# A change to a kernel

A Trainium2 kernel in raw Bass. Each change is traced through the code before it is run; then its result is given, and at the end why.

## The inputs

From the reference program:

~~~python
D_MODEL = 1024
BATCH = 1
SEQ = 512
DEPTH = 2
GRID_W = 64
CTX_LEN = 256
N_MIXERS = 2
N_GLA_LAYERS = (DEPTH + 1) // 2
N_MLA_LAYERS = DEPTH // 2
EPS = 1e-6
GLA_HEADS = 4
GLA_DK = D_MODEL // 2 // GLA_HEADS
GLA_DV = D_MODEL // GLA_HEADS
GLA_GATE_RANK = 16
GLA_GATE_NORMALIZER = 16.0
GLA_CHUNK = 64
GLA_IN = 2 * GLA_HEADS * GLA_DK + 2 * GLA_HEADS * GLA_DV
MLA_HEADS = 8
MLA_NOPE = 128
MLA_ROPE = 64
MLA_QK = MLA_NOPE + MLA_ROPE
MLA_V = 128
MLA_Q_RANK = 384
MLA_KV_RANK = 256
MLA_DOWN = MLA_Q_RANK + MLA_KV_RANK + MLA_ROPE
ROPE_THETA = 10000.0
ROPE_FREQS = MLA_ROPE // 4
Q_BLOCK = 128
D_FF = 2816
CONV_W = 3
HEAD_DIM = 64
SWA_Q_HEADS = 8
SWA_KV_HEADS = 2
WINDOW = 128
BLOCK = 128
DIFF_HEADS = 4
DIFF_QK_DIM = 64
DIFF_V_DIM = 2 * DIFF_QK_DIM
D_FF_2 = ((8 * D_MODEL // 3 + 127) // 128) * 128
CONV_WIDTH = 3
NEG = -1e30
SWA_Q = SWA_Q_HEADS * HEAD_DIM
SWA_KV = SWA_KV_HEADS * HEAD_DIM
DIFF_Q = DIFF_HEADS * 2 * DIFF_QK_DIM
DIFF_V = DIFF_HEADS * DIFF_V_DIM
def setup_inputs(seed=0):
    out = dict(first_inputs(seed))
    for name, value in second_inputs(seed + 1).items():
        if name != "x":
            out[name + "_2"] = value
    return out
def setup_inputs(seed=0):
    import zlib
    import numpy as np
    out = dict(_drawn_inputs(seed))
    spreads = {}
    factors = {'gla_gate_b': 4.126,
     'gla_out_norm': 4.358,
     'mla_q_lora_norm': 8.0,
     'mla_kv_lora_norm': 3.168,
     'mla_q_norm': 8.0,
     'mla_k_norm': 8.0,
     'ffn_conv_b': 3.029,
     'qn_a_2': 8.0,
     'kn_a_2': 8.0,
     'sink_2': 8.0,
     'qn_b_2': 5.516,
     'kn_b_2': 5.922,
     'lk2_2': 4.175,
     'subln_2': 3.916,
     'g_ffn_2': 3.25,
     'conv_b_2': 4.673}
    for name, (base, spread) in spreads.items():
        noise = np.random.default_rng([zlib.crc32(name.encode()), seed]).standard_normal(out[name].shape)
        drawn = base * np.exp(spread * noise) if base else spread * noise
        out[name] = __import__('jax').numpy.asarray(drawn.astype(out[name].dtype))
    for name, factor in factors.items():
        out[name] = (out[name] * factor).astype(out[name].dtype)
    return out
~~~

## The kernel

This version passes the check below. Parts that the changes do not touch are left out, as marked.

~~~python
from contextlib import ExitStack
import numpy as np
import concourse.bass as bass
from concourse import mybir
F32 = mybir.dt.float32
F32R = mybir.dt.float32r
I32 = mybir.dt.int32
ALU = mybir.AluOpType
ACT = mybir.ActivationFunctionType
AX = mybir.AxisListType
P = 128
D = 1024
DT = D // P
NX, NC_ = 512, 256
NT = NX + NC_
# ... lines 16 to 19 left out
FIRST_RAW = 3
# ... lines 21 to 41 left out
C_ID, C_ONE, C_BLK, C_LAM, C_SEL, C_FIX = 0, 128, 256, 384, 390, 392
# ... lines 43 to 84 left out
        self.sems, self.n, self.passed = sems, {k: 0 for k in sems}, []
    def at(self, name, lag=0, on=None):
        v = self.n[name] - lag
        return (self.sems[on or name], v) if v > 0 else None
    def next(self, name, by=1):
        self.n[name] += by
        return self.at(name)
# ... lines 92 to 190 left out
def laid_out(g):
    x = np.concatenate([g["x"][0], g["ctx"][0]], axis=0)
    return {
# ... lines 194 to 197 left out
        "c_rows": np.ascontiguousarray(np.broadcast_to(np.concatenate([g["c"].reshape(-1), g["c_ctx"].reshape(-1)]), (P, 2048))),
# ... lines 199 to 221 left out
def build(nc, A, out):
    ctx = ExitStack()
    with ctx:
# ... lines 225 to 233 left out
        X = sb("X", [P, DT, NT])
        T = sb("temps", [P, 6, NT])
        SQSUM = sb("square_sum", [P, NT])
        CF = sb("fixed_constants", [P, C_FIX])
# ... lines 238 to 242 left out
        ST = sb("row_stats", [P, 64])
# ... lines 244 to 253 left out
        SINK = v_("sinks", 0, 16)
        ROWS = [k for k, _, _ in weight_tiles()]
# ... lines 256 to 269 left out
        PS = ctx.enter_context(nc.psum_tensor("psum", [P, 8, 512], F32))
# ... lines 271 to 303 left out
        def f_(start, size):
            return AF[:, start:start + size]
        def r_(start, size):
            return AR[:, start:start + size]
        def hi_of(nt):
            return lambda k, a=0, n=None: r_(k * nt + a, n or nt)
        def lo_of(nt):
            return lambda k, a=0, n=None: r_(8 * nt + k * nt + a, n or nt)
        ADA0 = 12288
        def ada_weights(k):
            return f_(ADA0 + k * 2048, 2048)
# ... lines 315 to 319 left out
        def ada_block(b):
            if b < MIX_BLOCKS:
                return f_(MIX0 + b % 4 * 1024, 1024)
            return ADA_IN[:, :] if b % 2 else f_(C_ROWS[1] + 2048, 1024)
# ... lines 324 to 329 left out
        def raw_rows(at, c_at, shift_at, mod, gain):
            return dict(part=lambda k, lo, s: r_(at(k, lo) + (0 if s is SEG_X else c_at), seg_n(s)),
                        row=lambda k, lo: lambda a, n: r_(at(k, lo) + a, n),
                        shift=lambda k, lo: r_(at(k, lo) + shift_at, 2),
                        mod=lambda k: MOD[:, mod + 2 * k:mod + 2 * k + 2] if c_at else MOD[:, mod + 2 * k:mod + 2 * k + 1].broadcast_to([P, 2]),
# ... lines 335 to 338 left out
        def later_rows(gain):
            return dict(part=lambda k, lo, s: r_(RAW0 + 8 * lo * NX + k * NX, NX), shift=None, gain=lambda k, s: gain(k))
        def raw_of(rows, lo):
            return lambda k, a, n: rows["row"](k, lo)(a, n)
        def wide_of(lo):
            return lambda k, a=0, n=NT: r_(NORMAL(8 * lo + k) + a, n)
# ... lines 345 to 353 left out
        def raw_shift(j):
            return ST[:, 48 + 2 * j:50 + 2 * j]
# ... lines 356 to 360 left out
        def halves(ap):
            return ap.rearrange("p (a b) -> p a b", a=2)
        RS = X[:, 0:2, NX:NT]
        SCALED = [ADA_IN[:, 0:NX], ADA_IN[:, NX:2 * NX]]
        QA0, KA0, VA0, QB0, KB0, VB0, PT2, E2 = 8192, 10240, 10752, 11264, 13312, 15360, 17408, 19456
        names = """setup_dma x_in0 x_in1 x_in2 x_in3 x_in4 x_in5 x_in6 x_in7 pc_dma w_in0 w_in1 w_in2 w_in3 w_in4 w_in5 ada_in0 ada_in1 ada_in2 ada_in3 ada_in4 ada_in5 ada_in6 ada_in7 rows_in rows_silu block_in0 block_in1 block_in2 block_in3 late_in0 late_in1 out_dma w2_dma
            vt_in ready act_own dve_own w_hi w_lo lin_done free_a free_v
            tr_done cs_made ada_done ada_turned rows_made mod_made res_sq sq_added sum_done rs_made t_made h_hi h_done
# ... lines 369 to 375 stand in the diff
            if kind == 1:
                return v_("conv_w", l * 132 + tap * 44 + part * FT + half * FH + i)
            return v_("conv_w2", l * 66 + tap * FT + half * FH + i)
        def bias_col(kind, l, part, half, i):
            if kind == 1:
                return v_("conv_b", l * 44 + part * FT + half * FH + i)
            return v_("conv_b2", l * 22 + half * FH + i)
# ... lines 383 to 415 left out
        LATENTS = ((3, NX, LC0, 384, CNQ0), (2, NT, LC0 + 3 * NX, 256, CN0), (1, NT, LC0 + 3 * NX + 2 * NT, 64, None))
        E1 = [T[:, 2 + n, :] for n in range(4)]
        KV_ROOT, KPE_ROOT, KPE_SQ = (f_(a, NT) for a in (6144, 9216, 8448))
        KV_BUFS = [X[:, 3 * t:3 * t + 3, NX:NT] for t in range(2)]
# ... lines 420 to 422 left out
        DOWN_RS = X[:, 0:3, NX:NT]
# ... lines 424 to 430 left out
        def value_rows(i):
            return f_(MV0 + i % 6 * D + i // 6 * NX, NX)
        def down_latent(m):
            return f_(LC0 + (m * NX if m < 3 else 3 * NX + (m - 3) * NT), NX if m < 3 else NT)
        def down_shift(m):
            return ST[:, 48 + 2 * m:50 + 2 * m]
        MLA_ROPES, ROPES, ROPE_LAG = 5, 13, 4
        MLA_TAILS = 20
        KPE_TURNED = f_(8448, NX)
        ROTATED = [ADA_IN[:, 0:NX], ADA_IN[:, NX:2 * NX]]
# ... lines 441 to 446 stand in the diff
            return max(0, q - 1), min(3, q + 1) - max(0, q - 1) + 1
        block = ctx.enter_context(nc.Block())
        const, weights = A["const"], A["weights"]
        NFIX = [C_FIX + i * PC for i in range(4)]
        @block.sync
        def _(sp):
            C = Counts(sems)
# ... lines 454 to 460 left out
            for k in range(DT):
                sp.dma_start(X[:, k, :], xt[:, k, :]).then_inc(*C.out(f"x_in{k}", 16))
# ... lines 463 to 476 left out
            sp.dma_start(f_(C_ROWS[0], 2048), A["c_rows"]).then_inc(*C.out("rows_in", 16))
# ... lines 478 to 482 left out
            for t in range(4, N_TILES):
# ... lines 484 to 487 left out
                if t == FFN_T[0] + 3:
                    sp.dma_start(f_(C_ROWS[1], 2048), A["c_rows"]).then_inc(*C.out("rows_in", 16))
# ... lines 490 to 496 left out
            for m in range(DT):
                sp.wait_ge(*C.next("free_v"))
                sp.dma_start(out[:, m * NX:(m + 1) * NX], X[:, m, 0:NX]).then_inc(*C.out("out_dma", 16))
# ... lines 500 to 530 left out
        def _(pe):
            C = Counts(sems)
            ident, ones, blk = CF[:, C_ID:C_ID + P], CF[:, C_ONE:C_ONE + P], CF[:, C_BLK:C_BLK + P]
            mm = pe.matmul
            def linear(n, segs, hi, lo, free, slots, ready=None, between=None, upper=0, inside=None, freed=None):
# ... lines 536 to 541 left out
                n_k = ROWS[tiles[0]]
                for k in range(n_k):
# ... lines 544 to 546 left out
                    for t in tiles:
                        if inside is not None and k == 0:
                            pe.wait_ge(sems["w_lo"], t + 1)
                        for a, (w, x) in enumerate(((w_hi(t), hi), (w_hi(t), lo), (w_lo(t), hi))):
                            for s, m in pieces(segs):
                                last = mm(lin_at(t, segs, slots, upper)[:, s:s + m], w[:, c], x(k, s, m),
                                          start=(k == 0 and a == 0), stop=(k == n_k - 1 and a == 2))
                        if k == n_k - 1:
# ... lines 555 to 559 left out
            def progress(name, n):
                base = C.n[name]
                C.n[name] += n
                return lambda k: (sems[name], base + k + 1)
# ... lines 564 to 674 left out
                def at(d, t):
                    return PS[:, d, t * P:(t + 1) * P] if t < 4 else PS[:, 2, d * 256 + (t - 4) * P:d * 256 + (t - 3) * P]
# ... lines 677 to 743 left out
            def ffn(segs, raw=False):
# ... lines 745 to 751 left out
                else:
# ... lines 753 to 757 left out
                    base = C.n["up_taken"]
                    C.n["up_taken"] += FIRST_RAW
                    for n, count in enumerate((0, 1, 2, 3) if segs is ALL else (0, 0, 3, 3)):
                        freed = (sems["up_taken"], base + count) if count else ()
# ... lines 762 to 767 left out
            class Tail:
                def __init__(self):
                    self.n = 0
                def stage2(self, spec, behind):
# ... lines 772 to 781 left out
                    else:
                        for t in range(width(spec["segs"]) // P):
                            last = pe.transpose(dst[:, t * P:(t + 1) * P], T[:, par, t * P:(t + 1) * P], ident)
# ... lines 785 to 817 left out
            def lin(n, s):
# ... lines 819 to 822 left out
                if s["latent"] == "q":
                    h2, l2 = (lambda k, a, m: r_(CNQ0 + k * NX + a, m)), (lambda k, a, m: r_(CNQ0 + 1536 + k * NX + a, m))
                else:
                    h2, l2 = (lambda k, a, m: r_(CN0 + k * NT + a, m)), (lambda k, a, m: r_(CN0 + 1536 + k * NT + a, m))
# ... lines 827 to 831 left out
            def value_row(i):
# ... lines 833 to 840 left out
                for k in range(2):
                    w = slice(k * NX, (k + 1) * NX)
                    rows_hi, rows_lo = r_(a + k * NT, P), r_(a + 1536 + k * NT, P)
# ... lines 844 to 852 left out
            first = C.n["nm_made"]
            def block_of(n):
                return 2 * (n // 8) + n % 2, n // 2 % 4
            def plain(n):
                h, q = block_of(n)
                if n >= 2:
                    pe.wait_ge(sems["e_made"], n - 1)
                for a, m in ((0, NX), (NX, NC_)):
                    mm(flat(2 + n % 2)[:, a:a + m], f_(QN0 + h * NX + q * P, P), f_(MK0 + h * NT + a, m), start=True, stop=False)
# ... lines 862 to 869 left out
            def turn(n):
                pe.wait_ge(sems["p_made"], n + 1)
                if n:
                    pe.wait_ge(sems["pt_made"], n)
                for t in range(6):
                    last = pe.transpose(flat(0)[:, t * P:(t + 1) * P], E1[n % 4][:, t * P:(t + 1) * P], ident)
                last.then_inc(*C.out("tp_done"))
            def values(n):
                h, q = block_of(n)
                pe.wait_ge(sems["pt_made"], n + 1)
                if q == 0 and h >= 2:
                    pe.wait_ge(sems["y_done"], h - 1)
# ... lines 882 to 884 left out
                if q == 3:
                    last.then_inc(*C.out("pv_done"))
# ... lines 887 to 908 left out
            for name in ("nm_made", "e_made", "p_made", "pt_made"):
                C.n[name] += 32
            residual(ONLY_X, hi_of(NX), lo_of(NX), progress("y_done", 8), 2, 4)
# ... lines 912 to 916 left out
            for l in range(2):
                def sums():
                    norm_sum(ONLY_X)
                    pe.wait_ge(*C.next("lam_in"))
                    mm(PS[:, 5, 0:2], ones, ST[:, 32:34], start=True, stop=True).then_inc(*C.out("lam_sum"))
                first, t0 = C.n["free_a"], C.n["lin_done"]
                tails, turns, normed = C.n["tail_sum"], MLA_ROPES + ROPES * l, MLA_NORMS + 13 * l
                base, fed = C.n["nm_made"], C.n["y_done"]
# ... lines 925 to 929 left out
                def tail(n):
# ... lines 931 to 935 left out
                    else:
                        for t in range(4):
                            last = pe.transpose(PS[:, 0, t * P:(t + 1) * P], T[:, n % 2, t * P:(t + 1) * P], ident)
                    last.then_inc(*C.out("tail_sum"))
                def scores(n):
# ... lines 941 to 943 left out
                    lo_k, n_k = window(q)
# ... lines 945 to 947 left out
                    else:
                        pe.wait_ge(sems["nm_made"], base + n)
                    for hf in range(2):
                        last = mm(PS[:, 4 + hf, 0:n_k * P],
                                  AF[64 * hf:64 * hf + 64, QA0 + j * NX + q * P:QA0 + j * NX + (q + 1) * P],
                                  AF[64 * hf:64 * hf + 64, KA0 + lo_k * P:KA0 + (lo_k + n_k) * P], start=True, stop=True)
                    last.then_inc(*C.out("sc_done"))
                def turn(n):
                    if not 0 <= n < 16:
# ... lines 957 to 963 stand in the diff
                        for t in range(n_k):
                            a = E2 + q * 1024 + hf * n_k * P + t * P
                            last = pe.transpose(PS[:, 6 + hf, t * P:(t + 1) * P], f_(a, P), ident)
                    last.then_inc(*C.out("tp_done"))
                def values(n):
                    if not 0 <= n < 16:
                        return
                    j, q = n // 4, n % 4
# ... lines 972 to 980 stand in the diff
                    last.then_inc(*C.out("pv_done"))
                wide = base + 16
                def wide_scores(n):
                    j, q = n // 4, n % 4
                    if q == 0:
                        pe.wait_ge(sems["rope_made"], turns + 10 + j)
                    if n == 0:
                        pe.wait_ge(sems["nm_made"], wide)
                    elif n == 1:
                        pe.wait_ge(sems["pt_made"], wide)
                    else:
                        pe.wait_ge(sems["e_made"], wide + n - 1)
# ... lines 993 to 999 left out
                    def at(k):
                        if n == 0 and k == 3:
                            sums()
                        if p is not None:
                            if k == 0:
                                scores(p)
                            if k == 2:
                                turn(p - 1)
                            if k == 4:
                                values(p - 2)
                                scores(p + 1)
                        if n == 17 and k == 3:
                            wide_scores(0)
                        if n and k == (3 if p is None else 5):
                            tail(n - 1)
                        if n == 17 and k == 6:
                            wide_scores(1)
                        if p is not None:
                            if k == 6:
                                turn(p)
                            if k == 7:
                                values(p - 1)
# ... lines 1022 to 1025 left out
                for name in ("nm_made", "e_made", "p_made", "pt_made"):
                    C.n[name] += 16
                base = C.n["nm_made"]
                def turn(n):
                    pe.wait_ge(sems["p_made"], base + n + 1)
                    if n:
                        pe.wait_ge(sems["pt_made"], base + n)
                    else:
                        taken_from(17)
                    for t in range(4):
                        last = pe.transpose(PS[:, 0, t * P:(t + 1) * P], f_(E2 + n % 4 * 1024 + t * P, P), ident)
                    last.then_inc(*C.out("tp_done"))
                def values(n):
                    j, q = n // 4, n % 4
                    pe.wait_ge(sems["pt_made"], base + n + 1)
                    if j and (j < 3 or q == 0):
                        pe.wait_ge(*C.at("sub_rs"))
                    elif j == 0:
                        pe.wait_ge(sems["y_done"], fed + 4)
# ... lines 1045 to 1047 left out
                    if q == 3:
                        last.then_inc(*C.out("pv_done"))
                def square_sum(j):
                    pe.wait_ge(*C.next("od_made"))
# ... lines 1052 to 1069 left out
                ready = progress("y_done", 4)
# ... lines 1071 to 1073 left out
                after = C.n["lin_done"]
                def last_block(k, t):
                    if k == 0 and t == after:
                        values(15)
                    if k == 0 and t == after + 2:
                        square_sum(3)
                for name in ("nm_made", "e_made", "p_made", "pt_made"):
                    C.n[name] += 16
                residual(ONLY_X, lambda k, a, n: hi2(k + 4, a, n), lambda k, a, n: lo2(k + 4, a, n), progress("y_done", 4), 3, 4, inside=last_block)
                ffn(ONLY_X, True)
        @block.scalar
        def _(act):
            C = Counts(sems)
            eps = CF[:, C_LAM + 5:C_LAM + 6]
            def step(out_, in_, func, signal, after=None, **kw):
                wait(act, after or C.before_last())
                act.activation(out_, in_, func, **kw).then_inc(*C.out(signal))
            def load_set(which):
                act.add_instruction(mybir.InstLoadActFuncSet(name=nc.get_next_instruction_name(), act_func_set_id=which))
            def inverse_root(dst, src, dim, signal):
                step(dst, src, ACT.Ln, "act_own", scale=1.0 / dim, bias=eps)
                step(dst, dst, ACT.Exp, signal, after=C.at("act_own"), scale=-0.5)
            def split_to(last):
                while C.n["w_hi"] <= min(last, N_TILES - 1):
                    t = C.n["w_hi"]
                    act.wait_ge(sems[f"w_in{t % N_IN}"], 16 * (t // N_IN + 1))
                    step(w_hi(t), raw(t), ACT.Copy, "w_hi")
# ... lines 1101 to 1107 left out
            def norm(segs, shift, dim=D, splits=((2, 2),)):
# ... lines 1109 to 1112 left out
                for after, n in splits:
                    if after < 0:
                        split_to(t + n)
                for k in range(DT):
                    act.wait_ge(*C.next("t_made"))
                    for s in segs:
                        step(r_(k * nt + s[0], seg_n(s)), T[:, (0, 1, 3)[k % 3], s[0]:s[1]], ACT.Identity,
                             "h_hi" if s is segs[-1] else "act_own", bias=shift(k, s))
                    for after, n in splits:
                        if after == k:
# ... lines 1123 to 1137 left out
            def factor():
                load_set(LN_EXP_SET)
                act.wait_ge(*C.next("sum_done"))
                inverse_root(RS, halves(PS[:, 4, :]), D, "rs_made")
            def raw_high(m, segs, rows):
                for s in segs:
                    step(rows["part"](m, 0, s), X[:, m, s[0]:s[1]], ACT.Identity,
                         "act_own" if rows["shift"] or s is not segs[-1] else "raw_hi", scale=rows["gain"](m, s), bias=v_("zero"))
                if rows["shift"]:
                    step(rows["shift"](m, 0), rows["mod"](m), ACT.Copy, "raw_hi")
# ... lines 1148 to 1172 left out
            def ffn_up(kind, l, half, segs):
                nt = width(segs)
                for i in range(FH):
                    raw = kind == 2
                    for part in range(2):
# ... lines 1178 to 1182 left out
                        if kind == 1 or part == 0:
# ... lines 1184 to 1197 left out
                            step(T[:, part, 0:nt], src, ACT.Identity, "u_made",
                                 after=C.at("act_own") if half == 0 and 2 * i + part < FIRST_RAW and kind == 1 else None,
# ... lines 1200 to 1225 left out
            def mod_shift(l, kind):
                base = l * 96 + (0 if kind == 0 else 24) * 2
# ... lines 1228 to 1303 left out
            def normed():
                step(ST[:, 8:8 + NTT], ST[:, 0:NTT], ACT.Ln, "act_own", after=C.at("sq_made"), scale=1.0 / 256, bias=eps)
                step(ST[:, 8:8 + NTT], ST[:, 8:8 + NTT], ACT.Exp, "act_own", after=C.at("act_own"), scale=-0.5)
                for t in range(NTT):
                    step(normed_piece(t), normed_piece(t), ACT.Identity, "on_made", after=C.at("act_own") if t == 0 else None,
                         scale=ST[:, 8 + t:9 + t])
# ... lines 1310 to 1342 left out
            def pipeline(specs, slots, latents):
                for n in range(len(specs) + 1):
                    latents(n)
                    if n < len(specs):
# ... lines 1347 to 1351 left out
                        else:
# ... lines 1353 to 1356 left out
                            step(T[:, 2 + par, 0:NX], src, ACT.Copy, "free_a")
# ... lines 1358 to 1368 left out
            def squares(m):
                n_t, nt, base, _, _ = LATENTS[m]
                wait(act, C.at("free_a"))
                for t in range(n_t):
                    step(KPE_SQ if m == 2 else T[:, t, 0:nt], f_(base + t * nt, nt), ACT.Square, "kpe_squared" if m == 2 else "lat_sq")
# ... lines 1374 to 1376 left out
            def latent_high(m):
                n_t, nt, _, _, dst = LATENTS[m]
                for t in range(n_t):
                    act.wait_ge(*C.next("t_made"))
                    if m:
                        step(thirds(r_(dst + t * nt, nt)), KV_BUFS[t], ACT.Copy, "h_hi")
                    else:
                        step(r_(dst + t * nt, nt), T[:, 3 if t % 2 == 0 else 5, 0:nt], ACT.Copy, "h_hi")
# ... lines 1385 to 1394 left out
            def value_row(i):
                act.wait_ge(*value_ready(i))
                step(value_rows(i), value_bank(i), ACT.Copy, "v_even")
# ... lines 1398 to 1414 left out
            SC = float(192) ** -0.5
            def exps(n):
                b = n % 2
                act.wait_ge(*C.next("nm_made"))
                step(E1[n % 4], flat(2 + b), ACT.Exp, "e_made", scale=SC,
                     bias=ST[:, 16 * b + 1:16 * b + 2], accum_out=ST[:, 16 * b + 2:16 * b + 3])
            def turned(n):
                act.wait_ge(*C.next("tp_done"))
                step(PT1[n % 4], flat(0), ACT.Copy, "pt_made")
            def outputs(h):
                act.wait_ge(*C.next("pv_done"))
                step(r_(h * NX, NX), PS[:, 2 + h % 2, :], ACT.Copy, "y_hi")
# ... lines 1427 to 1434 left out
            for p in range(18):
                for s in (2 * p, 2 * p + 1):
# ... lines 1437 to 1440 left out
                    if p > 4 and p % 4 == 1:
                        outputs(2 * (p // 4 - 1) + s % 2)
# ... lines 1443 to 1445 left out
            SC = 0.125
            for l in range(2):
# ... lines 1448 to 1452 left out
                def squared(n):
                    act.wait_ge(*C.next("raw_scaled"))
                    if n >= 2:
                        act.wait_ge(sems["tail_sum"], summed + n - 1)
                    step(T[:, n % 2, 0:NX], T[:, 2 + n % 2, 0:NX], ACT.Square if specs[n]["kind"] == "norm" else ACT.Copy, "free_a")
# ... lines 1458 to 1464 left out
                def exps(n):
# ... lines 1466 to 1468 left out
                    act.wait_ge(*C.next("nm_made"))
                    for hf in range(2):
                        e = f_(E2 + q * 1024 + hf * w, w)
                        step(e, e, ACT.Exp, "act_own", scale=SC, bias=ST[:, 16 * q + 4 + hf:16 * q + 5 + hf],
                             accum_out=ST[:, 16 * q + 8 + hf:16 * q + 9 + hf])
                    step(ST[:, 16 * q + 10:16 * q + 12], ST[:, 16 * q + 6:16 * q + 8], ACT.Exp, "e_made")
                def turned(n):
                    if not 0 <= n < 16:
                        return
# ... lines 1478 to 1486 stand in the diff
                    for c in range(2):
                        step(f_(E2 + q * 1024 + c * NX, NX), PS[:, 4 + 2 * (n % 2) + c, :], ACT.Exp,
# ... lines 1489 to 1498 stand in the diff
                    if p is not None:
                        turned(p - 1)
                        exps(p)
                        tail_root(n - 1)
# ... lines 1503 to 1508 stand in the diff
                outputs(3)
                C.n["tail_made"] += 18
                C.n["tail_sum"] += 18
                def turned(n):
                    act.wait_ge(*C.next("tp_done"))
                    step(PTB[:, :, n % 4 * P:(n % 4 + 1) * P], PS[:, 0, :].rearrange("p (t q) -> p t q", q=P),
                         ACT.Copy, "pt_made")
                def taken(j):
                    act.wait_ge(*C.next("pv_done"))
                    if j == 3:
                        step(T[:, 1, 0:NX], PS[:, 2, :], ACT.Square, "od_made")
                    step(T[:, 0, 0:NX], PS[:, 2, :], ACT.Copy, "act_own")
                    if j < 3:
                        step(T[:, 1, 0:NX], PS[:, 2, :], ACT.Square, "od_made")
# ... lines 1523 to 1525 left out
                def outputs(j):
                    act.wait_ge(*C.next("t_made"))
                    step(r_(j * NX + 4 * NX, NX), T[:, 3, 0:NX], ACT.Copy, "y_hi")
                for n in range(16):
# ... lines 1530 to 1539 left out
                    if n > 4 and n % 4 == 3:
                        outputs(n // 4 - 1)
                taken(3)
                rooted(3)
                outputs(3)
# ... lines 1545 to 1547 left out
        def _(dve):
            C = Counts(sems)
            def step(op, signal, *args, after=None, **kw):
                wait(dve, after or C.before_last())
                op(*args, **kw).then_inc(*C.out(signal))
            tt, stt, ts, cp = dve.tensor_tensor, dve.scalar_tensor_tensor, dve.tensor_scalar, dve.tensor_copy
            def split_to(last):
                while C.n["w_lo"] <= min(last, N_TILES - 1):
                    t = C.n["w_lo"]
                    dve.wait_ge(sems["w_hi"], t + 1)
                    step(tt, "w_lo", w_lo(t), raw(t), w_hi(t).bitcast(F32), ALU.subtract)
# ... lines 1559 to 1563 left out
            def up_norm(segs, gain, shift):
# ... lines 1565 to 1568 left out
                def scaled(k):
                    for s in segs:
                        step(stt, "t_made" if s is segs[-1] else "dve_own", T[:, (0, 1, 3)[k % 3], s[0]:s[1]], X[:, k, s[0]:s[1]],
                             gain(k, s), T[:, 2, s[0]:s[1]], ALU.mult, ALU.mult)
                def taken(j):
# ... lines 1574 to 1576 left out
                    step(tt, "up_taken", halves(raw_taken_to(segs, j)), halves(src[:, 0:nt]), halves(T[:, 2, 0:nt]), ALU.mult)
                scaled(0)
                for k in range(DT):
# ... lines 1580 to 1582 left out
                    for s in segs:
                        hi, lo = [wide_of(n)(k, s[0], seg_n(s)) if segs is ALL else (hi_of, lo_of)[n](NX)(k, s[0], seg_n(s)) for n in range(2)]
                        step(stt, "h_done" if s is segs[-1] else "dve_own", lo,
                             T[:, (0, 1, 3)[k % 3], s[0]:s[1]], shift(k, s), hi.bitcast(F32), ALU.add, ALU.subtract)
# ... lines 1587 to 1594 left out
            def raw_low(m, rows, segs):
                dve.wait_ge(*C.next("raw_hi"))
                for s in segs:
                    step(stt, "dve_own" if rows["shift"] or s is not segs[-1] else "raw_done", rows["part"](m, 1, s), X[:, m, s[0]:s[1]],
                         rows["gain"](m, s), rows["part"](m, 0, s).bitcast(F32), ALU.mult, ALU.subtract)
                if rows["shift"]:
                    step(tt, "raw_done", rows["shift"](m, 1), rows["mod"](m), rows["shift"](m, 0).bitcast(F32), ALU.subtract)
            def add_square(m, nt):
# ... lines 1603 to 1605 left out
                step(tt, "sq_added", SQSUM[:, 0:nt], SQSUM[:, 0:nt], T[:, 4 + m % 2, 0:nt], ALU.add, after=C.at("sq_added"))
            def modulation(b):
# ... lines 1608 to 1611 left out
                for s in (1, 0) if rows < 64 else (0,):
                    dst = ada_block(b) if s == 0 else scratch.rearrange("p a n -> p (a n)")[:, 0:1024]
                    step(dve.tensor_tensor_reduce, "dve_own" if s else "mod_made", dst, ada_block(b), f_(C_ROWS[late] + s * 1024, 1024),
# ... lines 1615 to 1619 left out
            def residual(segs, gate, squares, upper=0, rows=None):
                nt = width(segs)
                for m in range(8):
# ... lines 1623 to 1630 left out
                    for s in segs:
                        x = X[:, m, s[0]:s[1]]
                        step(stt, "free_v" if s is segs[-1] else "dve_own", x, lin_at(t, segs, 4, upper)[:, s[0]:s[1]], gate(m, s), x,
# ... lines 1634 to 1645 left out
            def conv(kind, l, half, i, part, segs, src):
                marks = []
                for s in segs:
                    n = seg_n(s)
                    u, b = T[:, part, s[0]:s[1]], src[:, s[0]:s[1]]
                    step(stt, "dve_own", u[:, 1:n], b[:, 0:n - 1], conv_col(kind, l, 0, part, half, i), u[:, 1:n], ALU.mult, ALU.add)
                    marks.append(C.at("dve_own"))
                for s, mark in zip(segs, marks):
                    n = seg_n(s)
                    u, b = T[:, part, s[0]:s[1]], src[:, s[0]:s[1]]
                    step(stt, "free_v" if s is segs[-1] else "dve_own", u[:, 0:n - 1], b[:, 1:n],
                         conv_col(kind, l, 2, part, half, i), u[:, 0:n - 1], ALU.mult, ALU.add, after=mark)
            def ffn_up(kind, l, half, segs):
                nt = width(segs)
                for i in range(FH):
                    raw = kind == 2
                    for part in range(2):
# ... lines 1663 to 1668 left out
                        if raw and part == 0:
                            dve.wait_ge(*C.at("lin_done"))
                            src = SCALED[i % 2]
                            step(tt, "raw_scaled", halves(src), halves(lin_at(t, segs, 4)), RS, ALU.mult)
# ... lines 1673 to 1785 left out
                step(tt, "dve_own", tile_decay(h), chunk[:, :, 0::2], chunk[:, :, 1::2], ALU.mult)
# ... lines 1787 to 1815 left out
            def masked(h, fill):
# ... lines 1817 to 1829 left out
                halves = [T[:, d, :].rearrange("p (a n) -> p a n", a=2) for d in range(2)]
# ... lines 1831 to 1845 left out
            def gated(h):
# ... lines 1847 to 1850 left out
                for v in range(2):
                    if h + 1 < GH:
                        step(tt, "gated", GATED[v], GATED[v], f_(r_tile(h, v), NT), ALU.mult)
                    else:
                        step(stt, "gated", GATED[v], turned(h, v), v_("gla_norm", v), f_(r_tile(h, v), NT), ALU.mult, ALU.mult)
            def low(h, v):
                dve.wait_ge(*C.next("h_hi"))
                step(tt, "h_done", r_(r_tile(h, v), NT), GATED[v], r_(y_tile(h, v), NT).bitcast(F32), ALU.subtract)
# ... lines 1859 to 1868 left out
            for h in range(GH):
# ... lines 1870 to 1886 left out
                else:
                    gated(h - 1)
                    for v in range(2):
                        low(h - 1, v)
            gated(GH - 1)
            for v in range(2):
                low(GH - 1, v)
            residual(ALL, mod_col(0, 16), True, 1, UP_ROWS[ALL])
            ffn(1, 0, ALL, mod_gain(0, 1), mod_col(0, 24), mod_col(0, 40), next_gain=DOWN_ROWS)
            def rotate(dst, key=False):
# ... lines 1897 to 1899 left out
                step(tt, "dve_own", f_(dst, NX), f_(dst, NX), CP[:, PC_COS:PC_COS + NX], ALU.mult)
                step(tt, "rope_made", f_(dst, NX), f_(dst, NX), SQSUM[:, 0:NX], ALU.add, after=C.at("dve_own"))
            def pipeline(specs, latents):
                def tail(n):
# ... lines 1904 to 1907 left out
                    step(stt, "tail_made", f_(s_["dst"], nt), key_buffer(n) if n >= FIRST_KEY else T[:, 2 + n % 2, 0:nt], v_(s_["gain"]),
                         T[:, 4 + n % 2, 0:nt], ALU.mult, ALU.mult)
                for n in range(len(specs) + 1):
                    latents(n)
                    if FIRST_KEY <= n <= LAST_KEY:
# ... lines 1913 to 1915 left out
                        step(cp, "key_taken", key_buffer(n), lin_at(t, ALL, 2), after=C.at("rope_made") if n == FIRST_KEY + 2 else None)
# ... lines 1917 to 1927 left out
            def taken(m):
# ... lines 1929 to 1933 left out
                step(tt, "down_taken" if m < 3 else "dve_own", halves(to[:, 0:NX]), halves(src[:, 0:NX]), DOWN_RS[:, 0:2], ALU.mult)
                if m >= 3:
                    step(tt, "down_taken", to[:, NX:NT], src[:, NX + 2:WIDE], DOWN_RS[:, 2], ALU.mult)
            def latent_sum(m):
                nt, n_t = NX if m == 0 else NT, 3 - m
                dve.wait_ge(*C.next("lat_sq", n_t))
                for t in range(1, n_t):
                    step(tt, "lat_sum" if t == n_t - 1 else "dve_own", SQSUM[:, 0:nt],
                         T[:, 0, 0:nt] if t == 1 else SQSUM[:, 0:nt], T[:, t, 0:nt], ALU.add, after=None if t == 1 else C.at("dve_own"))
            def latent(m):
                n_t, nt, base, _, dst = LATENTS[m]
                dve.wait_ge(*C.next("rs_made"))
                for t in range(n_t):
                    buf = T[:, 3 if t % 2 == 0 else 5, 0:nt]
                    step(stt, "t_made", buf, f_(base + t * nt, nt), v_("q_lora", t), T[:, 4, 0:nt], ALU.mult, ALU.mult)
                    dve.wait_ge(*C.next("h_hi"))
                    a = dst + t * nt
                    step(tt, "cn_done", r_(a + 1536, nt), buf, r_(a, nt).bitcast(F32), ALU.subtract)
            def latents(n):
                _, nt, base, _, dst = LATENTS[1]
                if n == 0:
                    dve.wait_ge(*C.next("rs_made"))
                    for t in range(2):
                        step(stt, "t_made", KV_BUFS[t], thirds(f_(base + t * nt, nt)), v_("kv_lora", t), thirds(KV_ROOT), ALU.mult, ALU.mult)
                if n == 1:
                    dve.wait_ge(*C.next("rs_made"))
                    step(stt, "kpe_made", f_(KPE0, nt), f_(LATENTS[2][2], nt), v_("kn_rope"), KPE_ROOT, ALU.mult, ALU.mult)
                if n == 2:
                    for t in range(2):
                        dve.wait_ge(*C.next("h_hi"))
                        a = dst + t * nt
                        step(tt, "cn_done", thirds(r_(a + 1536, nt)), KV_BUFS[t], thirds(r_(a, nt).bitcast(F32)), ALU.subtract)
# ... lines 1966 to 1984 left out
            SC = float(192) ** -0.5
            def negated_max(n):
# ... lines 1987 to 1989 left out
                step(dve.reduce_max, "dve_own", ST[:, 16 * b:16 * b + 1], flat(2 + b), AX.X)
                step(ts, "nm_made", ST[:, 16 * b + 1:16 * b + 2], ST[:, 16 * b:16 * b + 1], -SC, None, ALU.mult, after=C.at("dve_own"))
            def probs(n):
                b = n % 2
                dve.wait_ge(*C.next("e_made"))
                step(dve.reciprocal, "dve_own", ST[:, 16 * b + 3:16 * b + 4], ST[:, 16 * b + 2:16 * b + 3])
                step(ts, "p_made", E1[n % 4], E1[n % 4], ST[:, 16 * b + 3:16 * b + 4], None, ALU.mult, after=C.at("dve_own"))
            def low(h):
                dve.wait_ge(*C.next("y_hi"))
                step(tt, "y_done", r_(8 * NX + h * NX, NX), PS[:, 2 + h % 2, :], r_(h * NX, NX).bitcast(F32), ALU.subtract)
# ... lines 2000 to 2010 left out
            for p in range(1, 18):
# ... lines 2012 to 2015 left out
                if ended is not None:
                    low(ended)
                if p < 16:
                    probs(2 * p)
                    probs(2 * p + 1)
                if ended is not None:
                    low(ended + 1)
            residual(ONLY_X, mod_col(1, 16), True, 4, UP_ROWS[ONLY_X])
            ffn(1, 1, ONLY_X, mod_gain(1, 1), mod_col(1, 24), mod_col(1, 40), next_gain=later_rows(lambda m: v_("g_attn", m)))
# ... lines 2025 to 2030 stand in the diff
                t0 = ahead()
                dve.wait_ge(*C.next("rs_made"))
                dve.wait_ge(*C.next("lam_exp"))
                step(tt, "dve_own", LAM[:, 2:3], LAM[:, 1:2], LAM[:, 0:1], ALU.subtract)
                step(tt, "dve_own", LAM[:, 3:4], LAM[:, 2:3], CF[:, C_LAM + l:C_LAM + l + 1], ALU.add, after=C.at("dve_own"))
                step(tt, "dve_own", LAM[:, 4:5], v_("subln", l), CF[:, C_LAM + 2 + l:C_LAM + 3 + l], ALU.mult)
                SC = 0.125
                def stats(n):
                    q = n % 4
                    lo_k, w = window(q)
                    w *= P
# ... lines 2042 to 2066 stand in the diff
                    step(tt, "raw_scaled", halves(T[:, 2 + n % 2, 0:NX]), halves(lin_at(t0 + n, ONLY_X, 2, t0)), RS, ALU.mult,
                         after=C.at("tail_made") if n >= 2 else None)
                def tail(n):
                    s_ = specs[n]
                    if s_["kind"] == "norm":
                        dve.wait_ge(*C.next("tail_rs"))
                        step(stt, "tail_made", f_(s_["dst"], NX), T[:, 2 + n % 2, 0:NX], v_(s_["gain"], l), T[:, 4 + n % 2, 0:NX],
                             ALU.mult, ALU.mult)
# ... lines 2075 to 2078 left out
                def wide_maxima(n):
                    b, s = n % 2, 16 * (n % 4)
                    dve.wait_ge(*C.next("sc_done"))
                    step(dve.reduce_max, "dve_own", ST[:, s:s + 2], PS[:, 4 + 2 * b:6 + 2 * b, :], AX.X)
                    step(ts, "nm_made", ST[:, s + 4:s + 6], ST[:, s:s + 2], -SC, None, ALU.mult, after=C.at("dve_own"))
                def wide_probs(n):
                    s = 16 * (n % 4)
                    e = [f_(E2 + n % 4 * 1024 + c * NX, NX) for c in range(2)]
                    dve.wait_ge(*C.next("e_made"))
                    step(dve.reciprocal, "dve_own", ST[:, s + 12:s + 14], ST[:, s + 8:s + 10])
                    known = C.at("dve_own")
                    step(ts, "dve_own", e[0], e[0], ST[:, s + 12:s + 13], None, ALU.mult, after=known)
                    step(tt, "dve_own", ST[:, s + 14:s + 15], ST[:, s + 13:s + 14], LAM[:, 3:4], ALU.mult)
                    step(stt, "p_made", e[0], e[1], ST[:, s + 14:s + 15], e[0], ALU.mult, ALU.add, after=C.at("dve_own"))
                for n in range(1, 19):
                    p = band_step(n)
                    if n == 18:
                        wide_maxima(1)
                    scaled(n - 1)
                    if n == 18:
                        wide_probs(0)
                    if p:
                        probs(p - 1)
# ... lines 2102 to 2108 stand in the diff
                        tail(n - 2)
                    if n >= 4 and specs[n - 4].get("rope") is not None:
                        rotate(specs[n - 4]["rope"])
                    if n < BAND:
                        ahead()
                    if p is not None and p < 16:
                        probs(p)
                    if n == 17:
                        wide_maxima(0)
                    if n >= BAND and specs[n - 1]["kind"] != "norm":
                        tail(n - 1)
                    if p is not None and p + 1 < 16:
                        maxima(p + 1)
                low(3)
                C.n["tail_sum"] += 18
                def scaled_out():
                    dve.wait_ge(*C.next("sub_rs"))
                    step(stt, "t_made", T[:, 3, 0:NX], T[:, 0, 0:NX], LAM[:, 4:5], T[:, 2, 0:NX], ALU.mult, ALU.mult, after=C.at("y_done"))
                def low(j):
                    dve.wait_ge(*C.next("y_hi"))
                    step(tt, "y_done", r_(j * NX + 12 * NX, NX), T[:, 3, 0:NX], r_(j * NX + 4 * NX, NX).bitcast(F32), ALU.subtract)
                for n in range(16):
                    if n:
                        wide_probs(n)
# ... lines 2133 to 2136 left out
                    else:
                        dve.wait_ge(*C.at("lin_done"))
                        x = X[:, n // 2, 0:NX]
# ... lines 2140 to 2142 left out
                    if n > 4 and n % 4 == 0:
                        low(n // 4 - 2)
                low(2)
                split_to(C.n["lin_done"] + 2)
                scaled_out()
                low(3)
# ... lines 2149 to 2167 left out
~~~

## The check

Each version is built for the chip and then run in the instruction-level simulator with its race detector on. The run must end, and the outputs must be finite and agree with the reference within bounds. A version can fail by a data race, a semaphore race, a deadlock, NaN or inf, wrong values, a read of memory that it has not written, or a refusal by the build. The simulator fills memory that was never written with NaN and refuses most reads of bytes that still belong to an earlier tile. The race detector takes semaphore waits and drains, with what follows from them, as order. Queue order serves between TensorE's matmuls and transposes, except in the row-tile case below; on another engine it does not order a compute instruction's write after an earlier compute instruction's read, whatever the distance. It also counts as data races, when nothing orders them, two engines on one PSUM bank and 32-partition quadrant, reads included; two matmuls from different row tiles of one tiling mode into one bank and quadrant; and two Pool instructions in which different Q7 cores both read or both write the same 16 partitions, the cores being counted from each operand's start partition. A wait on an engine's compute instruction covers its earlier compute instructions. Most reads of SBUF or PSUM bytes last written under another tensor's name are refused, padding included.

## Change 1, to the kernel above

~~~diff
--- before.py
+++ after.py
@@ -369,7 +369,7 @@
             vt_done z_shared z_done z_taken l_made b_made exps_made ends_made ks_made lk_made qk_made q2_made kt_done kt_made sc_done mt_made
             state_done upd o_done o_taken sq_made on_made ot_done ot_taken gated u_made silu_made prod_made act_hi act_ready
             tail_sum tail_rs tail_made rot_in0 rot_in1 kpe_in rope_made down_taken key_taken v_done v_even v_odd up_taken lat_sq lat_sum kpe_squared cn_done kpe_made
-            nm_made e_made p_made tp_done pt_made pv_done y_hi y_done od_made
+            nm_made e_made p_made tp_done pt_made pv_done factor_made y_scaled y_hi y_done od_made
             lam_in lam_sum lam_exp sub_rs zero_made raw_hi raw_done raw_scaled dve_gate""".split()
         sems = {n: ctx.enter_context(nc.semaphore(n)) for n in names}
         def conv_col(kind, l, tap, part, half, i):
@@ -441,6 +441,11 @@
         PT1 = [AF[:, PT0 + i * NT:PT0 + (i + 1) * NT] for i in range(4)]
         PTB = AF[:, PT2:PT2 + 2048].rearrange("p (t q) -> p t q", q=NX)
         BAND = 9
+        SCALED_AFTER = 12
+        NORMED = X[:, 2:4, NX:NT]
+        FACTOR, FACTOR_COPY = PS[:, 4:8, 3 * P:4 * P], f_(E2 + 3 * 1024 + NX, NX)
+        def one_over_sums(q):
+            return f_(E2 + (1 + q // 2) * 1024 + 6 * P + q % 2 * P, P)
         def band_step(n):
             return 2 * (n - BAND) if BAND <= n < 18 else None
         def window(q):
@@ -957,7 +962,7 @@
                         return
                     q = n % 4
                     lo_k, n_k = window(q)
-                    pe.wait_ge(sems["p_made"], base + n + 1)
+                    pe.wait_ge(sems["e_made" if n < SCALED_AFTER else "p_made"], base + n + 1)
                     if n:
                         pe.wait_ge(sems["pt_made"], base + n)
                     for hf in range(2):
@@ -972,9 +977,12 @@
                     lo_k, n_k = window(q)
                     pe.wait_ge(sems["pt_made"], base + n + 1)
                     if q == 0 and j:
-                        pe.wait_ge(sems["y_done"], fed + j)
-                    for hf in range(2):
-                        for t in range(n_k):
+                        pe.wait_ge(sems["y_scaled"], 3 * l + j)
+                    if n < SCALED_AFTER:
+                        pe.wait_ge(sems["p_made"], base + n + 1)
+                        pe.transpose(FACTOR[:, q, :], one_over_sums(q), ident)
+                    for t in range(n_k):
+                        for hf in range(2):
                             a = PT2 + (q % 2) * 1024 + hf * n_k * P + t * P
                             last = mm(PS[64 * hf:64 * hf + 64, 2, q * P:(q + 1) * P],
                                       f_(VA0 + (lo_k + t) * P + 64 * hf, 64), f_(a, P), start=(t == 0), stop=(t == n_k - 1))
@@ -1478,9 +1486,16 @@
                     w = window(n % 4)[1] * P
                     act.wait_ge(*C.next("tp_done"))
                     step(f_(PT2 + n % 2 * 1024, 2 * w).rearrange("p (h k) -> p h k", h=2), PS[:, 6:8, 0:w], ACT.Copy, "pt_made")
+                def factor_copied(j):
+                    act.wait_ge(*C.next("pv_done", 4))
+                    step(FACTOR_COPY.rearrange("p (t q) -> p t q", q=P), FACTOR, ACT.Copy, "factor_made")
                 def outputs(j):
-                    act.wait_ge(*C.next("pv_done", 4))
-                    step(r_(j * NX, NX), PS[:, 2, :], ACT.Copy, "y_hi")
+                    if j < 3:
+                        act.wait_ge(*C.next("y_scaled"))
+                        step(halves(r_(j * NX, NX)), NORMED, ACT.Copy, "y_hi")
+                    else:
+                        act.wait_ge(*C.next("pv_done", 4))
+                        step(r_(j * NX, NX), PS[:, 2, :], ACT.Copy, "y_hi")
                 def wide_exps(n):
                     q = n % 4
                     act.wait_ge(*C.next("nm_made"))
@@ -1489,10 +1504,10 @@
                              "e_made" if c else "act_own", scale=SC, bias=ST[:, 16 * q + 4 + c:16 * q + 5 + c],
                              accum_out=ST[:, 16 * q + 8 + c:16 * q + 9 + c])
                 for n in range(1, 18):
-                    squared(n - 1)
                     p = band_step(n)
                     if p is not None and p >= 6 and p % 4 == 2:
-                        outputs((p - 6) // 4)
+                        factor_copied((p - 6) // 4)
+                    squared(n - 1)
                     if p is None:
                         tail_root(n - 1)
                     ahead()
@@ -1503,6 +1518,8 @@
                     if p is not None:
                         turned(p)
                         exps(p + 1)
+                    if p is not None and p >= 6 and p % 4 == 2:
+                        outputs((p - 6) // 4)
                 wide_exps(0)
                 squared(17)
                 wide_exps(1)
@@ -2025,6 +2042,7 @@
             specs = second_specs(QA0, KA0, VA0, QB0, KB0, VB0)
             one = lambda m, s: G1S[:, 0:1]
             dve.wait_ge(*C.next("pc_dma", 16))
+            step(ts, "dve_own", SINK, SINK, -1.0, None, ALU.mult)
             for l in range(2):
                 for c in range(2):
                     step(tt, "lam_in" if c else "dve_own", ST[:, 32 + c:33 + c], v_(f"lq{c + 1}", l), v_(f"lk{c + 1}", l), ALU.mult)
@@ -2042,25 +2060,32 @@
                     return f_(E2 + q * 1024, 2 * w).rearrange("p (h k) -> p h k", h=2), 16 * q, w, PC_MASK + (lo_k - q + 1) * P
                 def maxima(n):
                     e, s, w, m = stats(n)
-                    sink = SINK[:, l * 8 + 2 * (n // 4):l * 8 + 2 * (n // 4) + 2]
+                    neg_sink = SINK[:, l * 8 + 2 * (n // 4):l * 8 + 2 * (n // 4) + 2]
                     dve.wait_ge(*C.next("sc_done"))
                     step(tt, "dve_own", e, PS[:, 4:6, 0:w],
                          CP[:, m:m + w].rearrange("p (h k) -> p h k", h=1).broadcast_to([P, 2, w]), ALU.add)
                     step(dve.reduce_max, "dve_own", ST[:, s:s + 2], e, AX.X, after=C.at("dve_own"))
-                    step(stt, "dve_own", ST[:, s + 2:s + 4], ST[:, s:s + 2], SC, sink, ALU.mult, ALU.max, after=C.at("dve_own"))
-                    known = C.at("dve_own")
-                    step(ts, "dve_own", ST[:, s + 4:s + 6], ST[:, s + 2:s + 4], -1.0, None, ALU.mult, after=known)
-                    step(tt, "nm_made", ST[:, s + 6:s + 8], sink, ST[:, s + 2:s + 4], ALU.subtract)
+                    step(stt, "dve_own", ST[:, s + 4:s + 6], ST[:, s:s + 2], -SC, neg_sink, ALU.mult, ALU.min,
+                         after=C.at("dve_own"))
+                    step(tt, "nm_made", ST[:, s + 6:s + 8], ST[:, s + 4:s + 6], neg_sink, ALU.subtract, after=C.at("dve_own"))
                 def probs(n):
                     e, s, w, _ = stats(n)
                     dve.wait_ge(*C.next("e_made"))
                     step(tt, "dve_own", ST[:, s + 12:s + 14], ST[:, s + 8:s + 10], ST[:, s + 10:s + 12], ALU.add)
+                    if n < SCALED_AFTER:
+                        step(dve.reciprocal, "p_made", one_over_sums(n % 4).rearrange("p (h o) -> p h o", h=2),
+                             ST[:, s + 12:s + 14].rearrange("p (h o) -> p h o", o=1).broadcast_to([P, 2, 64]), after=C.at("dve_own"))
+                        return
                     step(dve.reciprocal, "dve_own", ST[:, s + 12:s + 14], ST[:, s + 12:s + 14], after=C.at("dve_own"))
                     step(tt, "p_made", e, e, ST[:, s + 12:s + 14].rearrange("p (h o) -> p h o", o=1).broadcast_to([P, 2, w]), ALU.mult,
                          after=C.at("dve_own"))
+                def values_scaled(j):
+                    dve.wait_ge(*C.next("factor_made"))
+                    step(tt, "y_scaled", NORMED, halves(PS[:, 2, :]), halves(FACTOR_COPY), ALU.mult)
                 def low(j):
                     dve.wait_ge(*C.next("y_hi"))
-                    step(tt, "y_done", r_(j * NX + 8 * NX, NX), PS[:, 2, :], r_(j * NX, NX).bitcast(F32), ALU.subtract)
+                    step(tt, "y_done", halves(r_(j * NX + 8 * NX, NX)), NORMED if j < 3 else halves(PS[:, 2, :]),
+                         halves(r_(j * NX, NX).bitcast(F32)), ALU.subtract)
                 tails, normed = C.n["tail_sum"], C.n["tail_rs"]
                 def scaled(n):
                     dve.wait_ge(sems["lin_done"], t0 + n + 1)
@@ -2102,7 +2127,9 @@
                     if p is not None and p < 16:
                         maxima(p)
                     if p is not None and p >= 6 and p % 4 == 2:
-                        low((p - 6) // 4)
+                        values_scaled((p - 6) // 4)
+                    if p is not None and p >= 8 and p % 4 == 0:
+                        low((p - 8) // 4)
                     if n < 18 and p is not None:
                         ahead()
                     if n >= 2 and (specs[n - 2]["kind"] == "norm" or n < BAND + 1):
~~~

### Trace

1. The hunks, in order.
- Names: semaphores `factor_made`, `y_scaled` added.
- Constants: `SCALED_AFTER = 12`; `NORMED = X[:, 2:4, NX:NT]`; `FACTOR` is columns 384:512 of PSUM banks 4 to 7; `FACTOR_COPY` and `one_over_sums(q)` lie inside the E2 area.
- PE `turn`: waits on `e_made` instead of `p_made` for n < 12.
- PE `values`: waits on `y_scaled` instead of `y_done`; adds a transpose into `FACTOR[:, q, :]`; swaps the t and hf loops.
- ACT: new `factor_copied`; `outputs` reads `NORMED` for j < 3; calls moved.
- DVE: `SINK` negated in place; `maxima` rewritten; `probs` writes reciprocals; new `values_scaled`; `low` reads `NORMED` and moves one step later.

2. Layout. `window` gives n_k = 2, 3, 3, 2 for q = 0..3, so e takes 512, 768, 768, 512 words of each 1024-word slot. `one_over_sums` sits at E2+1792, 1920 (free tail of slot 1) and 2816, 2944 (free tail of slot 2). `FACTOR_COPY` is E2+3584..4096, free in slot 3. Scores and turns use at most columns 0:384 of banks 4 to 7, so `FACTOR` columns are disjoint, but the banks are shared. `RS` is `X[:, 0:2, NX:NT]`, apart from `NORMED`.

3. Values. min(-SC·m, -sink) = -max(SC·m, sink), the old bias. ST[s+4] - neg_sink = sink - max, the old value. The reciprocal tile [q, h·64+o] transposes to partitions h·64+o, columns q, matching bank 2. The negation runs once, outside the l loop, for all 16 columns; later reads wait on a higher `dve_own` count, which covers it. With the loop swap, hf = 0 writes partitions 0:64 and hf = 1 writes 64:128. The Trainium skill, "PSUM — Partial Sum Buffer", states that groups in different quadrants of a bank are independent, so the interleaved `start` flags do not clear each other.

4. Counts. `y_scaled` rises 3 per layer; PE waits `3 * l + j` for j = 1..3, met by `values_scaled(j - 1)`. `pv_done`: three waits of 4 in `factor_copied`, one in `outputs(3)`, 16 in all. `y_hi`: `outputs` at p = 6, 10, 14 and the end; `low` at p = 8, 12, 16 and the end. Each new semaphore has one incrementing engine.

5. PE order per band step p: scores(p), turn(p-1), values(p-2), scores(p+1), tail, turn(p), values(p-1). The same page counts any two engines on one bank and quadrant as a collision, even at disjoint columns, so each `FACTOR` transpose is set against readers of its bank.
- values(p-2), even n, q = 0 or 2, bank 4 or 6. q = 0 writes bank 4 between scores(p) and scores(p+1). DVE `maxima(p)` reads `PS[:, 4:6, 0:w]` after `sc_done` of scores(p). Has it finished? The transpose waits `p_made >= base + n + 1`, with n = p-2, that is probs(p-2), issued in the previous DVE step. It also waits `pt_made` of n, ACT `turned(p-2)`, from the previous ACT step. `turn(p-1)` ahead of it waits `e_made` of p-1, which follows maxima(p-1) only. None of these follows maxima(p).

6. Real numbers. q = 0 means n = 0, 4, 8, so p = 2, 6, 10. At p = 2 (loop n = 10): PE runs scores(2), which waits `nm_made >= base + 2` (maxima(1)), then turn(1), then values(0). values(0): `pt_made >= base + 1`, no `y_scaled` wait as j = 0, `p_made >= base + 1`, then `pe.transpose(FACTOR[:, 0, :], ...)` into bank 4, all four quadrants. The wait for maxima(2) is `nm_made >= base + 3` in scores(3), which comes after values(0). DVE meanwhile waits on `sc_done` of scores(2) and reads banks 4 and 5 in `step(tt, "dve_own", e, PS[:, 4:6, 0:w], ...)`.

7. Do the linear's own waits close it? The `at(k)` hook runs inside linear n = 10. Its free-slot waits are left out; they concern slots of earlier linears. DVE order for loop n is scaled(n-1), probs(p-1), maxima(p). Whether ACT `n` and DVE `n` align with PE's n: DVE `band_step(n)` has the same p, and `scaled(n-1)` precedes maxima(p), so a wait on `raw_scaled` for linear n-1 or earlier lands before maxima(p). The tail(n-1) on PE comes at k == 5, after values(p-2), and depends on squared(n-1), again from scaled(n-1). `e_made` for p-1: ACT exps(1) waits `nm_made` of maxima(1). ACT `turned(0)` is in step p = 0. No printed wait puts maxima(2) before the transpose, and the other direction fails too: maxima(2) waits only on `sc_done` from scores(2), issued before the transpose. The `step` default `C.before_last()` is left out; it is DVE's own counter. So a PE write and a DVE read of bank 4 are unordered: a bank conflict at p = 2.

8. The other cases. At p = 6, values(4) waits `y_scaled >= 1`; `values_scaled(0)` is issued after maxima(6) on DVE, so that wait covers it; likewise p = 10. Only j = 0 lacks it. Correction to scope: the gap is at n = 0 of each layer. q = 2 (n = 2, p = 4), bank 6: turn(3) precedes it and ACT `turned(3)` reads `PS[:, 6:8, 0:w]`. values(2) waits `pt_made >= base + 3`, turned(2) only; `p_made` of probs(2) follows exps(2), which precedes turned(3) on ACT. A second unordered pair, bank 6. q = 1 (values(1) at k == 7, p = 2), bank 5: scores(3) precedes; maxima(3) reads bank 5 after probs(2); values(1) waits only probs(1) and turned(1), and turn(2) waits exps(2). Unordered as well. q = 3, bank 7: values(3) at p = 6... corrected, values(p-1) with p = 4; turn(4) precedes and turned(4) reads bank 7, not awaited.

9. Remaining places. `factor_copied(0)` reads banks 4 to 7 on ACT at p = 6 while DVE maxima(6) reads banks 4 and 5 and PE turn(5) writes 6 and 7; these come later. Deadlock: values(4) needs values_scaled(0), needing factor_copied(0), needing values(3), already issued; no cycle. Operands: one PSUM input in `values_scaled`, fp32 transpose, legal. `NORMED` is written by DVE before any read. `halves` on [P, 512] gives [P, 2, 256], the shape of `NORMED`.

10. Weighing. Values, counts and shapes hold, and no refusal by the build shows. The `FACTOR` transposes share banks 4 to 7 with DVE and ACT readers that no wait orders; the first is values(0) against maxima(2) on bank 4 in the first windowed layer. The forecast is a PSUM bank conflict reported as a data race.

Verdict before the run: it fails with a data race (chance of passing: 6 in 100).

### Result

The version failed with a data race.

~~~text
PsumBankConflict: PSUM bank conflict (core 0): DVE READ(psum) and the earlier PE WRITE(psum) both use PSUM bank 4, partitions 0-31, and nothing orders them: the earlier instruction is PE instruction #8312 and engine DVE is only synchronized with PE instructions through #8293.
Prior Instruction I-10296 :  PE Matmult wait:S[p_made]>=33 out=[dt.float32@psum_set+2432:[[4096, 128], [1, 128]]] in=[dt.float32@fixed_constants_set:[[392, 128], [1, 128]], dt.float32@arena_set+21248:[[32768, 128], [1, 128]]] start_tensor_calc=True stop_tensor_calc=True is_transpose=True tile_size=(128, 128) tile_position=(0, 0) 
Current Instruction I-24326 : DVE TensorTensor wait:S[dve_own]>=485 out=[dt.float32@arena_set+21504:[[32768, 128], [1, 768]]] in=[dt.float32@psum_set+2048:[[4096, 128], [512, 2], [1, 384]], dt.float32@phase_constants_set+1152:[[1536, 128], [0, 2], [1, 384]]] op=AluOpType.add  update:S[dve_own]++1
~~~

## Trying a fix

Steps 6 and 8 found it: the PE write is the `FACTOR[:, 0, :]` transpose of `values(0)`, the DVE read is `maxima(2)`, bank 4. Each transpose needs its bank drained first. `scores` and `turn` already wait for that; `factor_copied` additionally needs PE to wait on `factor_made`.

~~~diff
--- before.py
+++ after.py
@@ -953,4 +953,9 @@
                     else:
                         pe.wait_ge(sems["nm_made"], base + n)
+                    if n >= 6 and n % 4 == 2:
+                        pe.wait_ge(sems["factor_made"], 3 * l + n // 4)
+                    if n % 4 >= 2 and n - 2 < SCALED_AFTER:
+                        pe.wait_ge(sems["p_made"], base + n - 1)
+                        pe.transpose(FACTOR[:, (n - 2) % 4, :], one_over_sums((n - 2) % 4), ident)
                     for hf in range(2):
                         last = mm(PS[:, 4 + hf, 0:n_k * P],
@@ -966,4 +971,7 @@
                     if n:
                         pe.wait_ge(sems["pt_made"], base + n)
+                    if n and (n - 1) % 4 >= 2 and n - 1 < SCALED_AFTER:
+                        pe.wait_ge(sems["p_made"], base + n)
+                        pe.transpose(FACTOR[:, (n - 1) % 4, :], one_over_sums((n - 1) % 4), ident)
                     for hf in range(2):
                         for t in range(n_k):
@@ -979,7 +987,4 @@
                     if q == 0 and j:
                         pe.wait_ge(sems["y_scaled"], 3 * l + j)
-                    if n < SCALED_AFTER:
-                        pe.wait_ge(sems["p_made"], base + n + 1)
-                        pe.transpose(FACTOR[:, q, :], one_over_sums(q), ident)
                     for t in range(n_k):
                         for hf in range(2):
~~~

Banks 4 and 5 are written after the previous `maxima`, banks 6 and 7 after the previous `turned`, and the following `sc_done` or `tp_done` orders the next reader. All four transposes precede `values(3)`, so `pv_done` covers them. The `factor_made` wait of `scores(6)`, `scores(10)` and `scores(14)` needs only earlier work, hence no cycle. ACT reaches each copy after `exps`, which followed the last `maxima`. The remaining risk lies in left-out waits and in regions newly used. Chance of passing: 80 in 100.

The patched version passed the check.

The patched version passes, so the pair of the message is gone; it was not run on a chip. The patch cures the fault: each transpose follows a wait that frees its bank. Both added `p_made` waits repeat order that the waits of `scores` and `turn` already give: `nm_made` in `scores`, `e_made` in `turn`, and in `turn(12)` its own `p_made` wait. The patch also adds order: `scores(6)`, `scores(10)` and `scores(14)` wait for ACT's copy. No run tested the `factor_made` wait alone, so its need is not proven by a run.

## Why change 1 failed

The deciding rule stands in the check and in the Trainium skill, "PSUM — Partial Sum Buffer": two unordered engines may not use one bank and quadrant, and disjoint columns do not help. In the original kernel the next PE write to that bank came in `scores(3)`, behind `nm_made`. A chip would be harmed when the two accesses overlap: that page reports a collision error and wrong read data.

The trace in hindsight. Steps 5 to 7 decided it, and the message confirms their first pair. Step 7 had to leave aside the left-out free-slot waits and `C.before_last()`; the result shows that they do not order this pair.

The further pairs of step 8 are not in the message, which reports one pair. Step 8 lists the pairs of q = 1, 2 and 3 for j = 0 only; by the printed waits they recur for j = 1 and 2, since only the q = 0 calls wait on `y_scaled`. Step 9 named the reads of `factor_copied(0)` beside `maxima(6)` and `turn(5)` and passed over them with "these come later", which was wrong, because no printed wait makes them later: in the failing version only `values_scaled` waits on `factor_made`, and no printed wait orders `scores(6)`, `maxima(6)` or `turn(5)` after that copy. In the patched version `scores(6)` waits on it, and `maxima(6)` and `turn(5)` follow `scores(6)`.

To carry over. When a change adds an access to a PSUM bank that is already in use, list every read and write that another engine makes in the same bank and quadrants, the change's own other new accesses included, and find an order by waits in one direction or the other for each; disjoint columns do not separate two engines on one bank and quadrant.
